# A change to a kernel

A Trainium2 kernel in Tile. Each change is traced through the code before it is run; then its result is given, and at the end why.

## The inputs

From the reference program:

~~~python
D_MODEL = 1024
BATCH = 1
SEQ = 1024
DEPTH = 1
DEC_BATCH = 1
DEC_SEQ = 512
PAST_LEN = 128
EPS = 1e-6
HEAD_DIM = D_MODEL // 16
N_HEADS = 12
DILATED_GROUPS = ((128, 1), (512, 4), (2048, 16))
HEADS_PER_GROUP = N_HEADS // len(DILATED_GROUPS)
ATTN_WIDTH = N_HEADS * HEAD_DIM
ATTN_OUT_WIDTH = HEADS_PER_GROUP * HEAD_DIM
NUM_BUCKETS = 32
MAX_DISTANCE = 1024
NEG_INF = -1e30
D_HYENA = 3 * D_MODEL // 4
SHORT_CONV = 3
FILTER_BANDS = 16
FILTER_EMB = 1 + 2 * FILTER_BANDS
FILTER_HIDDEN = 64
DECAY_TARGET = 1e-2
FAST_DECAY_PCT = 0.3
SLOW_DECAY_PCT = 1.5
N_BRANCHES = 2
D_FF = 4 * D_MODEL
IN_PROJ_WIDTH = 3 * D_HYENA + 3 * ATTN_WIDTH + N_BRANCHES * D_MODEL
kernel_name = 'hyena_dilated_attn_encoder'
~~~

The reference program's inputs, by name, type and shape:

~~~text
x_prompt: float32 [1, 1024, 1024]
x_sample: float32 [1, 512, 1024]
c_prompt: float32 [1, 1024]
c_sample: float32 [1, 1024]
rel_bias: float32 [32, 12]
ada_w: float32 [1, 1024, 6144]
ada_b: float32 [1, 6144]
norm1_g: float32 [1, 1024]
w_in: float32 [1, 1024, 6656]
conv_w: float32 [1, 3, 2304]
conv_b: float32 [1, 2304]
filt_w1: float32 [1, 33, 64]
filt_b1: float32 [1, 64]
filt_w2: float32 [1, 64, 64]
filt_b2: float32 [1, 64]
filt_w3: float32 [1, 64, 64]
filt_b3: float32 [1, 64]
filt_freq: float32 [1, 64]
filt_w_out: float32 [1, 64, 1536]
hyena_d: float32 [1, 768]
q_norm_g: float32 [1, 12, 64]
k_norm_g: float32 [1, 12, 64]
w_hy_br: float32 [1, 768, 1024]
w_at_br: float32 [1, 256, 1024]
w_out: float32 [1, 1024, 1024]
norm2_g: float32 [1, 1024]
w_up: float32 [1, 1024, 4096]
w_down: float32 [1, 4096, 1024]
~~~

## The kernel

This version passes the check below. Parts that the changes do not touch are left out, as marked.

~~~python
import math
from contextlib import ExitStack
import numpy as np
import concourse.bacc as bacc
import concourse.bass as bass
import concourse.tile as tile
from concourse import mybir
from concourse.bass_utils import run_bass_kernel_spmd
F32 = mybir.dt.float32
F32R = mybir.dt.float32r
AF = mybir.ActivationFunctionType
ALU = mybir.AluOpType
AX = mybir.AxisListType
D = 1024
LA, LB = 1024, 512
DH = 768
NB, HEADS = 32, 12
EPS = 1e-6
MASK = -1e30
P16 = 16
LN_EXP, TRIG, SIGMOID = "natural_log_exp_and_others", "trig_and_small", "sigmoid_and_others"
MAGIC = 12582912.0
TWO_PI = 2.0 * math.pi
PI_C1 = 6.28125
PI_C2 = float(np.float32(TWO_PI - PI_C1))
PI_LIM = 3.1415925
BIAS = ((1, 191, 1, 384), (4, 255, 1, 512), (16, 127, 2, 256), (16, 127, 4, 256))
def _lin(a, b, n):
    f = np.float32
    step = (np.arange(n - 1, dtype=f) / f(n - 1)).astype(f)
    out = (f(a) * (f(1) - step) + f(b) * step).astype(f)
    return np.concatenate([out, [f(b)]]).astype(f)
def _bucket(rel):
    half, exact = NB // 2, NB // 4
    n = np.abs(rel)
    ret = np.where(rel > 0, half, 0)
    large = exact + (np.log(np.maximum(n, 1).astype(np.float32) / np.float32(exact))
                     / np.float32(math.log(1024 / exact)) * np.float32(half - exact)).astype(np.int32)
    large = np.minimum(large, half - 1)
    return ret + np.where(n < exact, n, large)
def _feats(L):
    f = np.float32
    t = _lin(0.0, 1.0, L)[:, None]
    bands = _lin(1e-4, 15, 16)[None, :]
    w = (f(TWO_PI) * np.arange(L, dtype=f)[:, None] / f(L)).astype(f)
    a = (bands * w).astype(f)
    return np.concatenate([t, np.cos(a), -np.sin(a)], axis=-1).astype(f), t
def _filter_consts(L):
    Q = 2 * L // 32
    J = Q // 4
# ... lines 51 to 63 left out
def _dft_consts():
    p = np.arange(32)
    def col(pv, r):
        ri, kp = r // 16, r % 16
        if ri == 0:
            return np.cos(2 * np.pi * pv * kp / 32)
        if kp == 0:
            return np.cos(np.pi * pv)
        return -np.sin(2 * np.pi * pv * kp / 32)
# ... lines 73 to 75 left out
    for r in range(32):
        for q in range(4):
# ... lines 78 to 81 left out
            c = col(p[:16], r)
            ib[q, r, :, q] = c if kp == 0 else 2 * c
    return (f1k.reshape(128, 128), f1u.reshape(128, 128), ib.reshape(128, 64))
def _stage2(L):
    N = 2 * L
    Q = N // 32
# ... lines 88 to 123 left out
    for m in (fw, bw):
        m = m.reshape(ntile // 4, 4, 128, 128).transpose(0, 2, 1, 3)
        out.append(np.ascontiguousarray(m, dtype=np.float32))
    return out
def _onehots():
    rel = np.arange(-64, 65)
    out = []
    for d, zero, step, W in BIAS:
# ... lines 132 to 137 left out
        m[32, ~ok] = MASK
        out.append(m)
    return np.concatenate(out, axis=1)
def _consts():
# ... lines 142 to 154 left out
    for gi in range(3):
        for hh in range(2):
            for f in range(128):
                pick[4 * gi + 2 * hh + f // 64::12, 2 * gi + hh, f] = 1.0
    c = {"c_sq": sq, "c_spread": spread, "c_onehot": _onehots(), "c_pick": pick.reshape(24, 768)}
    for n, L in (("a", LA), ("b", LB)):
# ... lines 161 to 163 left out
def _cols(v, n):
    return np.asarray(v).reshape(n, 128).T
def _layout(i):
# ... lines 167 to 170 left out
    a["cc"] = np.concatenate([i["c_prompt"], i["c_sample"]], axis=0)
    a["cct"] = np.concatenate([a["cc"], np.zeros((30, D), np.float32)]).reshape(32, 8, 128).transpose(2, 1, 0).reshape(128, 256)
    a["ada"] = i["ada_w"][0][:, 2048:].T.reshape(32, 128, D)
    def tiles(w, kt):
        n = w.shape[1] // 128
        return w.reshape(kt, 128, n, 128).transpose(2, 1, 0, 3).reshape(n, 128, kt * 128)
    a["ada1"] = i["ada_w"][0][:, :2048].reshape(4, 2, 128, 2, 4, 256).transpose(4, 0, 2, 1, 3, 5).reshape(4, 4, 128, 1024)
    w = i["w_in"][0]
    z = tiles(w[:, :2304], 8)
    order = [m for c in range(6) for m in (6 + c, 12 + c, c)]
    a["w_z"] = z[order]
    qk = tiles(w[:, 2304:2304 + 1536], 8)
    a["w_qk"] = qk[[m for g in range(3) for m in (2 * g, 2 * g + 1, 6 + 2 * g, 7 + 2 * g)]]
    a["w_v"] = tiles(w[:, 3840:4608], 8)
    g = tiles(w[:, 4608:], 8)
    a["w_g"] = g[[m for c in range(8) for m in (c, 8 + c)]]
    a["w_hy"] = tiles(i["w_hy_br"][0], 6)
    t = tiles(i["w_at_br"][0].reshape(2, 2, 64, D).transpose(1, 0, 2, 3).reshape(256, D), 2)
    a["w_at"] = t.reshape(2, 4, 128, 256).transpose(0, 2, 1, 3).reshape(2, 128, 1024)
    a["w_o"] = tiles(i["w_out"][0], 8)
    a["w_up"] = tiles(i["w_up"][0], 8)
    wd = i["w_down"][0].reshape(8, 4, 128, 4, 2, 128)
    a["w_dn"] = wd.transpose(0, 3, 2, 4, 1, 5).reshape(32, 128, 1024)
    cw = i["conv_w"][0].reshape(3, 18, 128)[:, order]
    cb = i["conv_b"][0].reshape(18, 128)[order]
    def dup(x):
        return np.concatenate([x, x])[:, None]
    parts = [
        _cols(i["ada_b"][0], 48), _cols(i["norm1_g"][0], 8), _cols(i["norm2_g"][0], 8),
        cw.transpose(2, 0, 1).reshape(128, 54), cb.T,
        _cols(i["q_norm_g"][0].reshape(-1), 6), _cols(i["k_norm_g"][0].reshape(-1), 6),
        dup(i["filt_b1"][0]), dup(i["filt_b2"][0]), dup(i["filt_b3"][0]), dup(i["filt_freq"][0]),
    ]
    a["pp"] = np.concatenate(parts, axis=1)
    def bd(w):
        k, n = w.shape
        m = np.zeros((2 * k, 2 * n), w.dtype)
        m[:k, :n] = w
        m[k:, n:] = w
        return m
    fw = np.zeros((128, 384 + DH), np.float32)
    fw[:66, :128] = bd(i["filt_w1"][0])
    fw[:, 128:256] = bd(i["filt_w2"][0])
    fw[:, 256:384] = bd(i["filt_w3"][0])
    wo = i["filt_w_out"][0]
    fw[:64, 384:] = wo[:, :DH]
    fw[64:, 384:] = wo[:, DH:]
    a["fw"] = fw
    a["hd"] = i["hyena_d"]
    a["rb"] = i["rel_bias"]
    return {k: np.ascontiguousarray(v) for k, v in a.items()}
class Seq:
    pass
class Side:
    def __init__(self, gen):
        self.gen, self.ready, self.done = gen, 0.0, False
class Unit:
    def __init__(self, chunks, body, ratio=0.5, before=None, after=None):
        self.chunks, self.body, self.ratio, self.before, self.after = chunks, body, ratio, before, after
        self.pool = False
MM = 0.216
RZA = 1.0
RQA = 0.7
RGA = 0.6
RQB = 0.4
RZB = 0.4
RGB = 0.4
RMA = 0.5
RMB = 0.2
LMLP = 4.0
LTAP = 1.2
LRS = 2.0
LSM = 2.5
LEX = 2.0
LPT = 2.0
LADA = 4.0
LRB = 2.5
WT = 2
WS1 = 1
WS2 = 3
WC1 = 2
WMID = 1
WA = 2
CAP = 8.0
CPM = 1000
LLD = 8.0
LY = 6.0
LSI = 0.5
ADAU = 0
G8 = 8
YAU = 12
O6 = 4
GP = 36
POOL = ("qkvB",)
ORD = ((0, 0), (1, 0), (1, 1), (0, 1), (1, 2), (0, 2))
def _program(ctx, tc, d, outs):
    nc = tc.nc
    cp = ctx.enter_context(tc.tile_pool(name="cp", bufs=1))
    wp = ctx.enter_context(tc.tile_pool(name="wp", bufs=2))
    gp = ctx.enter_context(tc.tile_pool(name="gp", bufs=GP))
    sp = ctx.enter_context(tc.tile_pool(name="sp", bufs=4))
    pp_mm = ctx.enter_context(tc.tile_pool(name="pmm", bufs=2, space=bass.MemoryType.PSUM))
    pp_s = ctx.enter_context(tc.tile_pool(name="ps", bufs=4, space=bass.MemoryType.PSUM))
    dp = ctx.enter_context(tc.tile_pool(name="dp", bufs=1, space=bass.MemoryType.DRAM))
    V, A, T, G_ = nc.vector, nc.scalar, nc.tensor, nc.gpsimd
    dma = nc.sync.dma_start
    cnt = [0]
    phase = ["init"]
    def tagged(name, gen):
        while True:
            old, phase[0] = phase[0], name
            try:
                c = next(gen)
            except StopIteration:
                return
            finally:
                phase[0] = old
            yield c
    def nm(s):
        cnt[0] += 1
        return f"{phase[0]}__{s}{cnt[0]}"
    def g(shape=(1024,), dt=F32):
        return gp.tile([128, *shape], dt, tag="g", name=nm("g"))
    def psm():
        return pp_mm.tile([128, 1024], F32, tag="mm", name=nm("mm"))
    def pss():
        return pp_s.tile([128, 512], F32, tag="s", name=nm("s"))
    def pss2():
        return pss().rearrange("p (a b) -> p a b", a=2)
    def dram(shape):
        return dp.tile(list(shape), F32, name=nm("dr"))
    rr = [0]
    def copy(out, in_):
        rr[0] += 1
        if rr[0] % CPM:
            A.copy(out, in_)
        else:
            V.tensor_copy(out, in_)
    held = [None]
    def table(name):
        if held[0] != name:
            A.preload_act_table_set(name)
            held[0] = name
    def split(raw, hi, lo, eng=None):
        A.copy(hi, raw)
        (eng or V).tensor_tensor(lo, raw, hi.bitcast(F32), ALU.subtract)
    clock, bal = [0.0], [0.0]
    sides = []
    def start(name, gen, first=False):
        s = Side(tagged(name, gen))
        sides.insert(0 if first else len(sides), s)
        return s
    def advance(s):
        r = next(s.gen, None)
        if r is None:
            sides.remove(s)
            s.done = True
            return 0.0
        c, lat = r
        clock[0] += c
        s.ready = clock[0] + lat
        return c
    def ready():
        return next((s for s in sides if s.ready <= clock[0]), None)
    def pump(c, ratio):
        clock[0] += c
        bal[0] = min(bal[0] + c * ratio, CAP)
        while bal[0] > 0:
            s = ready()
            if s is None:
                return
            bal[0] -= advance(s)
    def finish(*which):
        for w in which:
            while not w.done:
                s = w if w.ready <= clock[0] else ready()
                if s is None:
                    clock[0] = min(x.ready for x in sides)
                else:
                    advance(s)
    def par(gens, width):
        pend, act = list(gens), []
        end = 0.0
        while pend or act:
            while pend and len(act) < width:
                act.append([pend.pop(0), 0.0])
            k = next((a for a in act if a[1] <= clock[0]), None)
            if k is None:
                yield 0.0, min(a[1] for a in act) - clock[0]
                continue
            r = next(k[0], None)
            if r is None:
                act.remove(k)
                continue
            k[1] = clock[0] + r[0] + r[1]
            end = max(end, k[1])
            yield r[0], 0.0
        yield 0.0, max(end - clock[0], 0.0)
    def wdma(u):
        u.raw = []
        for i, (src, n) in enumerate(u.chunks):
            raw = g() if i else wp.tile([128, 1024], F32, tag="wraw", name=nm("wr"))
            dma(raw[:, :n], src)
            u.raw.append(raw)
    def wsplit(u):
        u.w = []
        for i, (src, n) in enumerate(u.chunks):
            if i:
                hi, lo = g(dt=F32R), g(dt=F32R)
            else:
                hi = wp.tile([128, 1024], F32R, tag="whi", name=nm("wh"))
                lo = wp.tile([128, 1024], F32R, tag="wlo", name=nm("wl"))
            split(u.raw[i][:, :n], hi[:, :n], lo[:, :n], G_ if u.pool else None)
            u.w.append((hi, lo))
        del u.raw
    def stream(units, first=0):
        n = len(units)
        for i, (name, u) in enumerate(units):
            if i < first:
                continue
# ... lines 391 to 402 left out
    csq = cp.tile([128, 514], F32, name="csq")
    ident, ones, f1k = (csq[:, 128 * n:128 * n + 128] for n in range(3))
    ibm = csq[:, 384:448]
    indh, indn = csq[:, 448:480], csq[:, 480:512]
    sel = csq[:, 512:514]
    spread = cp.tile([128, 4, 128], F32R, name="spread")
    f1uh, f1ul = (cp.tile([128, 128], F32R, name=n) for n in ("f1uh", "f1ul"))
    prm = cp.tile([128, 152], F32, name="prm")
    dma(prm, d["pp"])
    adab, n1g, n2g = prm[:, 0:48], prm[:, 48:56], prm[:, 56:64]
    cw, cb = prm[:, 64:118], prm[:, 118:136]
    gq, gk = prm[:, 136:142], prm[:, 142:148]
    fb, fr = prm[:, 148:151], prm[:, 151:152]
    gq8 = cp.tile([128, 6], F32, name="gq8")
    V.tensor_scalar(gq8, gq, 0.125, None, ALU.mult)
    fwt = cp.tile([128, 384], F32, name="fwt")
    def csq_load():
        dma(csq, d["c_sq"])
    def spread_load():
        t = g((640,))
        dma(t, d["c_spread"])
        V.tensor_copy(spread, t[:, 0:512].rearrange("p (a b) -> p a b", a=4))
        return t[:, 512:640]
    def consts_load(f1u):
        dma(fwt, d["fw"][:, 0:384])
        split(f1u, f1uh, f1ul)
    SA, SB = Seq(), Seq()
    for S, n, L, idx in ((SA, "a", LA, 0), (SB, "b", LB, 1)):
        S.n, S.N, S.L, S.idx = n, n.upper(), L, idx
        S.nch = L // 512
        S.Q = L // 16
        S.J = S.Q // 4
        S.nt = S.Q // 4
        S.tiles = L // 128
        S.od = (1, 4, L // 128)
        S.x = d["x" + n]
        S.out = outs[idx]
        S.feats, S.decay = d["c_feats_" + n], d["c_decay_" + n]
        S.fw, S.bw = d["c_fw_" + n], d["c_bw_" + n]
        S.q, S.k, S.v, S.vT, S.rq, S.O, S.st, S.wait = {}, {}, {}, {}, {}, {}, {}, {}
    class Feat:
        def __init__(self, S, dt=F32):
            self.S, self.dt, self.t = S, dt, {}
        def __call__(self, k):
            per = 1024 // self.S.L
            if k // per not in self.t:
                self.t[k // per] = g((per, self.S.L), self.dt)
            return self.t[k // per][:, k % per, :]
    ada = cp.tile([128, 2, 48], F32, name="adam")
    modA = cp.tile([128, 2, 2, 8], F32, name="modA")
    def mod(S, sec, m):
        c = sec * 8 + m
        return ada[:, S.idx, c:c + 1]
    cct = cp.tile([128, 256], F32, name="cct")
    def silu_cols():
        sg = g((256,))
        dma(cct, d["cct"])
        table(SIGMOID)
        A.activation(sg, cct, AF.Sigmoid)
        table(LN_EXP)
        V.tensor_tensor(cct, cct, sg, ALU.mult)
    def ada_load(qt):
        wts = []
        for k2 in range(4):
            wt = g((2, 512))
            w = dma(wt, d["ada1"][qt, k2].rearrange("p (a b) -> p a b", a=2))
            wts.append(wt)
        return wts, w.ins
    def ada_first(wts):
        ps = pss()
        for k in range(8):
            cg = 32 * (k % 4)
            T.matmul(ps[cg:cg + 32], cct[:, 32 * k:32 * k + 32], wts[k // 2][:, k % 2], start=k < 4, stop=k >= 4)
        return ps
    def ada_cols(qt, ps):
        av = ada.rearrange("p i (s h m) -> p i h s m", h=4, m=2)
        bv = adab.rearrange("p (s h m) -> p h s m", h=4, m=2)
        rows = g((512,))
        A.copy(rows, ps)
        po = pss()
        for m in range(4):
            mm = T.matmul(po[:, 2 * m:2 * m + 2], rows[:, 128 * m:128 * m + 128], sel, start=True, stop=True)
        pv = po[:, :8].rearrange("p (s m i) -> p i s m", s=2, i=2)
        for i in range(2):
            V.tensor_tensor(av[:, i, qt, 0:2], pv[:, i], bv[:, qt, 0:2], ALU.add)
        ada_scale(0, 2 * qt, 2)
        return mm.ins
    def ada_rest():
        csl = [g((1024,)) for _ in range(2)]
        for i in range(2):
            sg = g((1024,))
            dma(csl[i], d["cc"][i:i + 1].broadcast_to([128, 1024]))
            table(SIGMOID)
            A.activation(sg, csl[i], AF.Sigmoid)
            V.tensor_tensor(csl[i], csl[i], sg, ALU.mult)
        wt = []
        def load(c):
            t = g((1024,))
            dma(t, d["ada"][c - 16])
            wt.append(t)
        load(16)
        yield 0.0, 5.0
# ... lines 505 to 512 left out
        ada_scale(1)
    def ada_scale(n, k0=0, nk=8):
        gg = (n1g, n2g)[n]
        sc = 8 * (1, 4)[n] + k0
        for i in range(2):
            V.scalar_tensor_tensor(modA[:, n, i, k0:k0 + nk], ada[:, i, sc:sc + nk], 1.0, gg[:, k0:k0 + nk],
                                   ALU.add, ALU.mult)
    def rsqrt(a, y, t):
        table(LN_EXP)
        A.activation(y, a, AF.Ln)
        A.activation(y, y, AF.Exp, scale=-0.5)
        V.tensor_tensor(t, a, y, ALU.mult)
        V.scalar_tensor_tensor(t, t, -0.5, y, ALU.mult, ALU.mult)
        V.scalar_tensor_tensor(y, t, 1.5, y, ALU.add, ALU.mult)
    def row_rsqrt(src, col, ng):
        pq = pss()
        for c in range(ng):
            T.matmul(pq[32 * c:32 * c + 32, :256], col, src[:, 256 * c:256 * c + 256], start=True, stop=True)
        return (yield from row_root(pq, ng))
    def row_root(pq, ng):
        n = 32 * ng
        w = g((3, 256))
        a, y, t = (w[:n, i] for i in range(3))
        V.tensor_scalar(a, pq[:n, :256], EPS, None, ALU.add)
        yield 0.43, LRS
        rsqrt(a, y, t)
        wr = g((2, 256), F32R)
        split(y, wr[:n, 0], wr[:n, 1])
        yield 0.0, LRB
        return wr
    def row_spread(wr, b, ng):
        n = 32 * ng
        ps = pss()
        for c in (2 * b, 2 * b + 1):
            for p in range(2):
                T.matmul(ps[:, 256 * (c % 2):256 * (c % 2) + 256], spread[:n, c], wr[:n, p],
                         start=p == 0, stop=p == 1)
        return ps
    def square_sum(S, x, k):
        if k == 0:
            S.ss = g((S.L,))
            A.activation(S.ss, x, AF.Square)
        else:
            sq = g((S.L,))
            A.activation(sq, x, AF.Square)
            G_.tensor_tensor(S.ss, S.ss, sq, ALU.add)
    def norm_first(S, x):
        L, ng = S.L, 2 * S.nch
        pq = pss()
        for k in range(8):
            sq = g((L,))
# ... lines 564 to 567 left out
        gen = row_root(pq, ng)
        while True:
            try:
                next(gen)
# ... lines 572 to 575 left out
        for c in range(S.nch):
            (V.tensor_copy, A.copy)[c % 2](y[:, 512 * c:512 * c + 512], row_spread(wr, c, ng))
        yield y
    def norm_scale(S, x, y, n, ks):
        us = [g((S.L,)) for _ in ks]
        for k, u in zip(ks, us):
            V.scalar_tensor_tensor(u, x(k), modA[:, n, S.idx, k:k + 1], y, ALU.mult, ALU.mult)
        return us
    def norm_shift(S, us, n, hi, lo, ks):
        for k, u in zip(ks, us):
            A.activation(hi(k), u, AF.Identity, bias=mod(S, 3 * n, k))
        for k, u in zip(ks, us):
            V.scalar_tensor_tensor(lo(k), u, mod(S, 3 * n, k), hi(k).bitcast(F32), ALU.add, ALU.subtract)
    def norm_tiles(S, x, y, n, hi, lo, ks):
        norm_shift(S, norm_scale(S, x, y, n, ks), n, hi, lo, ks)
    def norm(S, x, n, hi, lo, summed=False):
        L = S.L
        if not summed:
# ... lines 594 to 596 left out
            yield 0.0, 3.0
        wr = yield from row_rsqrt(S.ss, indn, 2 * S.nch)
        S.ss = None
        y = g((L,))
        for c in range(S.nch):
            copy(y[:, 512 * c:512 * c + 512], row_spread(wr, c, 2 * S.nch))
        yield 0.43 * S.nch, 1.0
        for k in range(0, 8, 2):
# ... lines 605 to 609 left out
    def mm3(S, ps, w, xh, xl, kt, woff=0):
        wh, wl = w
        for k in range(kt):
            sl = slice(woff + 128 * k, woff + 128 * k + 128)
            for p, (ww, xx) in enumerate(((wh, xh), (wh, xl), (wl, xh))):
                for c in range(S.nch):
                    T.matmul(ps[:, 512 * c:512 * c + 512], ww[:, sl], xx(k)[:, 512 * c:512 * c + 512],
                             start=k == 0 and p == 0, stop=k == kt - 1 and p == 2)
            if k % 2 or S.nch == 2:
                yield 3 * MM * (2 if S.nch == 2 else 2)
    def filt_gen(S):
        L, J, Q, nt = S.L, S.J, S.Q, S.nt
        ncol = 32 * J
        S.spec = [dram((128, nt, 256)) for _ in range(3)]
# ... lines 624 to 668 left out
        yield from par([filt_third(S, th, sall, fwo) for th in range(3)], 1)
    def filt_third(S, th, sall, fwo):
        J, nt = S.J, S.nt
# ... lines 672 to 674 left out
        hd = sp.tile([1, 256], F32, tag="hd", name=nm("hd"), bufs=1)
# ... lines 676 to 695 left out
        def stage1(jg):
            st = g((4, 256))
            for jp in range(2):
                ps = pss2()
                for jj in range(2):
                    T.matmul(ps[:, jj], f1k, k2[jg][:, 2 * jp + jj], start=True, stop=True)
                copy(st[:, 2 * jp:2 * jp + 2], ps)
                yield 0.9, 0.0
            del k2[jg]
            dma(s1[4 * jg:4 * jg + 4].rearrange("j p c -> p j c"), st)
        yield from par([taps(jg) for jg in range(J // 4)], WT)
# ... lines 707 to 710 left out
        rn = sp.tile([128, 256], F32, tag="rn", name=nm("rn"), bufs=2)
# ... lines 712 to 717 left out
        yield from par([stage1(jg) for jg in list(range(1, J // 4 - 1)) + [0]], WS1)
# ... lines 719 to 732 left out
        yield from par([stage2(eg) for eg in range(nt // 4)], WS2)
        yield 0.0, 3.0
    def cmat(src, eg):
        cm = wp.tile([128, 4, 128], F32, tag="cm", name=nm("cm"), bufs=4)
        dma(cm, src[eg])
        return cm
    def stage2_load(S, s1, eg):
        Q, nt = S.Q, S.nt
        nl = 64 // Q
        v = s1.rearrange("j p c -> (j p) c").rearrange("(q r l e) c -> r l q e c", q=Q, r=2, l=nl, e=nt)
        t = g((4, 256))
        for r in range(2):
            for l in range(nl):
                p0 = 64 * r + Q * l
                dma(t[p0:p0 + Q], v[r, l][:, 4 * eg:4 * eg + 4])
        return t
    def conv_gen(S, th):
        J, Q, nt, L = S.J, S.Q, S.nt, S.L
# ... lines 751 to 774 left out
        yield from par([stage1(jg) for jg in range(J // 4)], WC1)
# ... lines 776 to 780 left out
        def middle(eg):
# ... lines 782 to 806 left out
            for ep in range(2):
                ps = pss2()
                for ee in range(2):
                    T.matmul(ps[:, ee], cb_[:, 2 * ep + ee], y[:, 2 * ep + ee], start=True, stop=True)
                copy(so[:, 2 * ep:2 * ep + 2], ps)
                yield 0.9, 0.0
            for r in range(2):
                for l in range(nl):
                    p0 = 64 * r + Q * l
                    dma(v2[r, l][:, 4 * eg:4 * eg + 4], so[p0:p0 + Q])
        yield from par([middle(eg) for eg in range(nt // 4)], WMID)
        yield 0.0, 3.0
        bt = []
        v3 = s2.rearrange("(j q) r c -> (q r) j c", q=4)
        for jg in range(J // 4):
            t = g((4, 256))
            dma(t, v3[:, 4 * jg:4 * jg + 4])
            bt.append(t)
        yield 0.0, 4.0
        for cc in range(2):
            ct = 2 * th + cc
            x0 = g((L,))
            dma(x0, S.x0[ct])
            yo = g((L,))
            for jh in range(J // 8):
                ps = pss().rearrange("c (p q) -> c p q", p=16)
                for j8 in range(8):
                    j = 8 * jh + j8
                    T.matmul(ps[:, :, 4 * j8:4 * j8 + 4], bt[j // 4][:, j % 4, 128 * cc:128 * cc + 128], ibm,
                             start=True, stop=True)
                xv = x0.rearrange("c (p h q) -> c p h q", p=16, q=32)[:, :, jh]
                yv = yo.rearrange("c (p h q) -> c p h q", p=16, q=32)[:, :, jh]
                V.tensor_tensor(yv, ps, xv, ALU.mult)
                yield 1.8, 0.0
            dma(S.yhy[ct], yo)
    def zhy_unit(S, ct, m, ratio):
        L = S.L
        i = 3 * ct + m
        def body(ws):
            if i == 0:
                S.x0 = [dram((128, L)) for _ in range(6)]
                S.yhy = [dram((128, L)) for _ in range(6)]
                S.uv = {}
            ps = psm()
            yield from mm3(S, ps, ws[0], S.uh, S.ul, 8)
            t = g((L,))
            A.activation(t, ps[:, :L], AF.Identity, bias=cb[:, i:i + 1], scale=cw[:, 18 + i:19 + i])
            V.scalar_tensor_tensor(t[:, 1:L], ps[:, 0:L - 1], cw[:, i:i + 1], t[:, 1:L], ALU.mult, ALU.add)
            V.scalar_tensor_tensor(t[:, 0:L - 1], ps[:, 1:L], cw[:, 36 + i:37 + i], t[:, 0:L - 1], ALU.mult, ALU.add)
            if m == 0:
                S.x1 = t
            elif m == 1:
                uv = g((L,))
                V.tensor_tensor(uv.rearrange("c (h p q) -> c p h q", p=16, q=4),
                                t.rearrange("c (p h q) -> c p h q", p=16, q=4),
                                S.x1.rearrange("c (p h q) -> c p h q", p=16, q=4), ALU.mult)
                S.uv.setdefault(ct // 2, []).append(uv)
                S.x1 = None
            else:
                dma(S.x0[ct], t)
        return Unit([(d["w_z"][i], 1024)], body, ratio)
    def q_unit(S, gi, f, ratio):
        L, dil, nt = S.L, S.od[gi], S.tiles
        def body(ws):
            if f == 0:
                S.q[gi] = Feat(S)
                S.rq[gi] = sp.tile([128, 4, 8], F32, tag=f"rq{S.n}{gi}", name=nm("rq"), bufs=1)
                S.wait[gi] = 0
            ps = psm()
            yield from mm3(S, ps, ws[0], S.uh, S.ul, 8)
            pv = ps[:, :L].rearrange("p (s r) -> p r s", r=dil)
            sq = g((L,))
            A.activation(sq.rearrange("p (r s) -> p r s", r=dil), pv, AF.Square)
            A.activation(S.q[gi](f).rearrange("p (r s) -> p r s", r=dil), pv, AF.Copy,
                         scale=gq8[:, 2 * gi + f:2 * gi + f + 1])
            S.wait[gi] += 1
            def post():
                yield 0.0, 2.5
                nq = L // 4
                pq = pss()
                for c in range(4):
                    T.matmul(pq[32 * c:32 * c + 32, :nq], indh, sq[:, nq * c:nq * c + nq], start=True, stop=True)
                sm = g((nq,))
                copy(sm[:, :nq], pq[:, :nq])
                yield 0.0017 * nq, 0.5
                pq = pss()
                for h in range(nq // 128):
                    T.transpose(pq[:, 128 * h:128 * h + 128], sm[:, 128 * h:128 * h + 128], ident)
                n2 = 2 * nt
                a = sp.tile([128, 16], F32, tag="sma", name=nm("sma"), bufs=2)
                y = sp.tile([128, 16], F32, tag="smy", name=nm("smy"), bufs=2)
                t = sp.tile([128, 16], F32, tag="smt", name=nm("smt"), bufs=2)
                V.tensor_scalar(a[:, :n2].rearrange("p (c h f) -> p c h f", c=4, f=2),
                                pq[:, :nq].rearrange("p (h c f) -> p c h f", c=4, f=32)[:, :, :, 0:2],
                                EPS, None, ALU.add)
                yield 0.0009 * nq, LRS
                rsqrt(a[:, :n2], y[:, :n2], t[:, :n2])
                V.tensor_copy(S.rq[gi][:, f:4:2, :nt].rearrange("p h i -> p i h"),
                              y[:, :n2].rearrange("p (i h) -> p i h", h=2))
                S.wait[gi] -= 1
                yield 0.0, 0.0
            start("qkv" + S.N, post(), True)
        return Unit([(d["w_qk"][4 * gi + f], 1024)], body, ratio)
    def k_unit(S, gi, f, ratio):
        L, dil = S.L, S.od[gi]
        def body(ws):
            if f == 0:
                S.k[gi] = Feat(S)
            ps = psm()
            yield from mm3(S, ps, ws[0], S.uh, S.ul, 8)
            raw, sq = g((L,)), g((L,))
            A.activation(sq, ps[:, :L], AF.Square)
            A.activation(raw, ps[:, :L], AF.Copy, scale=gk[:, 2 * gi + f:2 * gi + f + 1])
            S.wait[gi] += 1
            def post():
                yield 0.0, 2.5
                ng = 2 * S.nch
                wr = yield from row_rsqrt(sq, indh, ng)
                for c in range(S.nch):
                    cs = slice(512 * c, 512 * c + 512)
                    ps = row_spread(wr, c, ng)
                    V.tensor_tensor(S.k[gi](f).rearrange("p (r s) -> p s r", r=dil)[:, cs.start // dil:cs.stop // dil],
                                    raw[:, cs].rearrange("p (s r) -> p s r", r=dil),
                                    ps.rearrange("p (s r) -> p s r", r=dil), ALU.mult)
                yield 0.43 * S.nch, 0.0
                yield 0.0, 2.0
                S.wait[gi] -= 1
            start("qkv" + S.N, post(), True)
        return Unit([(d["w_qk"][4 * gi + 2 + f], 1024)], body, ratio)
    def v_unit(S, gi, f, ratio):
        L, dil, nt = S.L, S.od[gi], S.tiles
        if gi == 0:
            vt = [(0, 64)] + [(64 + 128 * i, 128) for i in range(nt - 1)] + [(L - 64, 64)]
        else:
            vt = [(128 * i, 128) for i in range(nt)]
        def post():
            yield 0.0, 2.5
            vT = S.vT.pop(gi)
            for i0 in range(0, len(vt), 4):
                vo = g((4, 256))
                for i1 in range(i0, min(i0 + 4, len(vt)), 2):
                    pair = vt[i1:i1 + 2]
                    ps = pss2()
                    for a_, (t0, n) in enumerate(pair):
                        for h in range(2):
                            T.transpose(ps[:n, a_, 128 * h:128 * h + 128], vT(h)[:, t0:t0 + n], ident)
                    o = i1 - i0
                    if all(n == 128 for _, n in pair):
                        copy(vo[:, o:o + len(pair)], ps[:, :len(pair)])
                    else:
                        for a_, (t0, n) in enumerate(pair):
                            copy(vo[:n, o + a_], ps[:n, a_])
                    for a_, (t0, n) in enumerate(pair):
                        S.v[gi].append((t0, n, vo[:, o + a_]))
                    yield 0.5, 0.0
            S.wait[gi] -= 1
            yield 0.0, 0.0
        def body(ws):
            if f == 0:
                S.v[gi] = []
                S.vT[gi] = Feat(S)
            ps = psm()
            yield from mm3(S, ps, ws[0], S.uh, S.ul, 8)
            copy(S.vT[gi](f).rearrange("p (r s) -> p r s", r=dil), ps[:, :L].rearrange("p (s r) -> p r s", r=dil))
            if f == 1:
                S.wait[gi] += 1
                start("qkv" + S.N, post(), True)
        return Unit([(d["w_v"][2 * gi + f], 1024)], body, ratio)
    def att_gen(S, gi):
        L, dil, nt = S.L, S.od[gi], S.tiles
        per = L // dil
        while S.wait[gi]:
            yield 0.0, 1.0
        O = Feat(S)
        st = sp.tile([128, 8, 8], F32, tag=f"st{S.n}{gi}", name=nm("st"), bufs=1)
        x0, bias = bias_load(S, gi)
        q, kx, rq, vts = S.q.pop(gi), S.k.pop(gi), S.rq.pop(gi), S.v.pop(gi)
        yield 0.0, 4.0
        def chain(i, hh):
            n0 = 128 * i
            if gi == 0:
                k0, k1 = max(0, n0 - 64), min(L, n0 + 192)
            else:
                k0 = n0 // per * per
                k1 = min(k0 + per, n0 + 192)
            nk = k1 - k0
            pieces = [(t0 - k0, min(n, k1 - t0), vv) for t0, n, vv in vts if k0 <= t0 < k1]
            np_ = len(pieces)
            ps = pss2()
            s = sp.tile([128, 2, 256], F32, tag="sc", name=nm("sc"), bufs=4)
            for f in range(2):
                T.matmul(ps[:, f, :nk], q(f)[64 * hh:64 * hh + 64, n0:n0 + 128],
                         kx(f)[64 * hh:64 * hh + 64, k0:k1], start=True, stop=True)
            for f in range(2):
                h = 2 * f + hh
                o = (k0 - n0 + 64, k0 - n0 + 128, 0)[gi] - x0
                V.scalar_tensor_tensor(s[:, f, :nk], ps[:, f, :nk], rq[:, 2 * hh + f, i:i + 1],
                                       bias[h][:, o:o + nk], ALU.mult, ALU.add)
            V.tensor_reduce(st[:, i, 2 * hh:2 * hh + 2], s[:, :, :nk], AX.X, ALU.max, negate=True)
            yield 0.0034 * nk, LSM
            table(LN_EXP)
            for f in range(2):
                sl = 2 * hh + f
                A.activation(s[:, f, :nk], s[:, f, :nk], AF.Exp, bias=st[:, i, sl:sl + 1],
                             accum_out=st[:, i, 4 + sl:5 + sl])
            yield 0.0, LEX
            pt = pss().rearrange("p (a b) -> p a b", a=4)
            pT = sp.tile([128, 4, 128], F32, tag="pT", name=nm("pT"), bufs=3)
            for f in range(2):
                for j, (o, n, _) in enumerate(pieces):
                    T.transpose(pt[:n, f * np_ + j], s[:, f, o:o + n], ident)
            if all(n == 128 for _, n, _ in pieces):
                copy(pT[:, :2 * np_], pt[:, :2 * np_])
            else:
                for j, (o, n, _) in enumerate(pieces):
                    copy(pT[:n, j:2 * np_:np_], pt[:n, j:2 * np_:np_])
            yield 0.22 * np_, LPT
            po = pss()
            for j, (o, n, vv) in enumerate(pieces):
                for f in range(2):
                    h = 2 * f + hh
                    T.matmul(po[64 * f:64 * f + 64, :128], vv[:n, 64 * h:64 * h + 64], pT[:n, f * np_ + j],
                             start=j == 0, stop=j == np_ - 1)
            t0 = n0 % per * dil + n0 // per
            copy(O(hh)[:, t0:t0 + 127 * dil + 1:dil], po[:, :128])
            yield 0.25 * np_, 0.0
        yield from par([chain(i, hh) for i in range(nt) for hh in range(2)], WA)
        S.O[gi], S.st[gi] = O, st
    def natural(S, gi, dt):
        dil, nt = S.od[gi], S.tiles
        m = S.L // dil // 128
        w = dt.rearrange("(h s r) c -> h s r c", h=m, r=dil)
        return [(slice(h, nt, m), w[h]) for h in range(m)]
    def combine_gen(S):
        L, nt = S.L, S.tiles
        st = {0: S.st[0]}
        for gi in (1, 2):
            dt = dram((L, 8))
            for ts_, v in natural(S, gi, dt):
                dma(v, S.st[gi][:, ts_])
            st[gi] = dt
        yield 0.0, 3.0
        for gi in (1, 2):
            t = sp.tile([128, 8, 8], F32, tag=f"nat{gi}", name=nm("nat"), bufs=1)
            dma(t[:, :nt], st[gi].rearrange("(i p) c -> p i c", p=128))
            st[gi] = t
        yield 0.0, 3.0
        m = sp.tile([128, 8, 4], F32, tag="cm_m", name=nm("cmm"), bufs=1)
        V.tensor_tensor(m[:, :nt], st[0][:, :nt, 0:4], st[1][:, :nt, 0:4], ALU.min)
        V.tensor_tensor(m[:, :nt], m[:, :nt], st[2][:, :nt, 0:4], ALU.min)
        den = sp.tile([128, 8, 4], F32, tag="cm_d", name=nm("cmd"), bufs=1)
        t = sp.tile([128, 8, 4], F32, tag="cm_t", name=nm("cmt"), bufs=1)
        w = sp.tile([128, 8, 12], F32, tag="cm_w", name=nm("cmw"), bufs=1)
        al = sp.tile([128, 8, 24], F32R, tag="cm_a", name=nm("cma"), bufs=1)
        for gi in range(3):
            wg = w[:, :nt, 4 * gi:4 * gi + 4]
            V.tensor_tensor(wg, m[:, :nt], st[gi][:, :nt, 0:4], ALU.subtract)
            table(LN_EXP)
            A.activation(wg, wg, AF.Exp)
            V.tensor_tensor(t[:, :nt] if gi else den[:, :nt], wg, st[gi][:, :nt, 4:8], ALU.mult)
            if gi:
                V.tensor_tensor(den[:, :nt], den[:, :nt], t[:, :nt], ALU.add)
        V.reciprocal(den[:, :nt], den[:, :nt])
        for gi in range(3):
            wg = w[:, :nt, 4 * gi:4 * gi + 4]
            V.tensor_tensor(wg, wg, den[:, :nt], ALU.mult)
        V.tensor_copy(al[:, :nt, 0:12], w[:, :nt])
        V.tensor_tensor(al[:, :nt, 12:24], w[:, :nt], al[:, :nt, 0:12].bitcast(F32), ALU.subtract)
        pick = g((6, 128), F32R)
        nc.gpsimd.dma_start(pick[:24], d["c_pick"].rearrange("p (a b) -> p a b", a=6))
        yield 0.0, 5.0
        aT = g((L,), F32R)
        for b in range(S.nch):
            pt = pss()
            for i in range(4):
                T.transpose(pt[:24, 128 * i:128 * i + 128], al[:, 4 * b + i].bitcast(F32), ident)
            copy(aT[:24, 512 * b:512 * b + 512], pt[:24])
            yield 0.45, 0.0
        yield 0.0, 1.5
        S.yath, S.yatl = Feat(S, F32R), Feat(S, F32R)
        for hh in range(2):
            for b in range(S.nch):
                cs = slice(512 * b, 512 * b + 512)
                for gi in range(3):
                    ps = pss()
                    T.matmul(ps, pick[:24, 2 * gi + hh], aT[:24, cs], start=True, stop=True)
                    o = S.O[gi](hh)[:, cs]
                    V.tensor_tensor(o, ps, o, ALU.mult)
                y = S.O[0](hh)[:, cs]
                G_.tensor_tensor(y, y, S.O[1](hh)[:, cs], ALU.add)
                G_.tensor_tensor(y, y, S.O[2](hh)[:, cs], ALU.add)
                split(y, S.yath(hh)[:, cs], S.yatl(hh)[:, cs])
                yield 0.65, 2.0
        S.O, S.st = {}, {}
    bias_d = []
    def bias_setup():
        rb = sp.tile([33, 12], F32, tag="rb", name="rb", bufs=1)
        dma(rb[0:32], d["rb"])
        V.memset(rb[32:33], 1.0)
        off = 0
        for bi, (_, _, _, W) in enumerate(BIAS):
            gi = min(bi, 2)
            oh = g((W,))
            dma(oh[:33], d["c_onehot"][:, off:off + W])
            yield 0.0, 3.0
            ps = pss()
            T.matmul(ps[0:4, :W], rb[:, 4 * gi:4 * gi + 4], oh[:33], start=True, stop=True)
            ev = g((512,))
            copy(ev[0:4, :W], ps[0:4, :W])
            dv = dram((4, W))
            dma(dv, ev[0:4, :W])
            dt = dram((129, 4, W))
            dma(dt[0:128], dv.unsqueeze(0).broadcast_to([128, 4, W]))
            bias_d.append(dt.rearrange("p h w -> (p h w)"))
            off += W
            yield 0.9, 0.0
    def bias_load(S, gi):
        bi = gi if gi < 2 else 2 + S.idx
        W = BIAS[bi][3]
        x0, nk = (128, 128) if gi == 1 and S.L == 512 else (0, W - 128)
        per = 1024 // max(nk, 256)
        out = []
        for h in range(4):
            if h % per == 0:
                t = g((per, nk))
            o, row = h * W + 127, 4 * W - 1
            sk = bias_d[bi][o:o + 128 * row].rearrange("(p w) -> p w", w=row)
            dma(t[:, h % per], sk[:, x0:x0 + nk])
            out.append(t[:, h % per])
        return x0, out
    def gate_unit(S, m, ratio):
        def body(ws):
            if m == 0:
                S.gt = [dram((128, S.L)) for _ in range(16)]
            ps = psm()
            yield from mm3(S, ps, ws[0], S.uh, S.ul, 8)
            t = g((S.L,))
            copy(t, ps[:, :S.L])
            dma(S.gt[m], t)
            if m == 15:
                S.uh = S.ul = None
        return Unit([(d["w_g"][m], 1024)], body, ratio)
    def load_y(S):
        S.yh, S.yl = Feat(S, F32R), Feat(S, F32R)
        for k in range(6):
            t = g((S.L,))
            dma(t, S.yhy[k])
            yield 0.0, 3.0
            split(t, S.yh(k), S.yl(k))
    def load_gate(S, m):
        gs = []
        for b in range(2):
            t = g((S.L,))
            dma(t, S.gt[2 * m + b])
            gs.append(t)
        return gs
    def mix_unit(S, m, ratio, before=None):
        L = S.L
        def body(ws):
# ... lines 1166 to 1176 left out
            ps = psm()
            yield from mm3(S, ps, ws[0], S.yh, S.yl, 6)
            V.tensor_tensor(gs[0], ps[:, :L], gs[0], ALU.mult)
            ps = psm()
            yield from mm3(S, ps, S.wat, S.yath, S.yatl, 2, woff=256 * (m % 4))
            V.tensor_tensor(gs[1], ps[:, :L], gs[1], ALU.mult)
            G_.tensor_tensor(S.mx(m), gs[0], gs[1], ALU.add)
# ... lines 1184 to 1190 left out
        if m % 4 == 0:
            ch.append((d["w_at"][m // 4], 1024))
        return Unit(ch, body, ratio, before)
    def out_unit(S, m, ratio, keep):
        L = S.L
# ... lines 1196 to 1211 left out
    def up_unit(S, n, ratio=0.5, after=None):
        L = S.L
# ... lines 1214 to 1227 left out
    def down_unit(S, gr, mp, ratio=0.5):
        L = S.L
        def body(ws):
            hs = [S.hid[4 * gr + k] for k in range(4)]
            for m2 in range(2):
                m = 2 * mp + m2
                ps = psm()
                yield from mm3(S, ps, ws[0], lambda k: hs[k][0], lambda k: hs[k][1], 4, woff=512 * m2)
                V.scalar_tensor_tensor(S.h(m), ps[:, :L], mod(S, 5, m), S.h(m), ALU.mult, ALU.add)
                if gr == 7:
                    dma(S.out[m], S.h(m))
            if mp == 3:
                for k in range(4):
                    del S.hid[4 * gr + k]
        return Unit([(d["w_dn"][4 * gr + mp], 1024)], body, ratio)
    def ff_units(S, ratio=0.5, after=None):
        us = [up_unit(S, n, ratio) for n in range(4)]
        for gr in range(8):
            if gr < 7:
                us.append(up_unit(S, 4 * gr + 4, ratio))
            us += [down_unit(S, gr, mp, ratio) for mp in range(4)]
            if gr < 7:
                us += [up_unit(S, n, ratio, after if n == 31 else None) for n in range(4 * gr + 5, 4 * gr + 8)]
        return us
    def feats(S):
        S.uh, S.ul = Feat(S, F32R), Feat(S, F32R)
    def prep(S):
        x = Feat(S)
        for k in range(8):
            dma(x(k), S.x[k])
        feats(S)
        yield 0.0, 4.0
        yield from norm(S, x, 0, S.uh, S.ul)
    def seq(*gens):
        for gen in gens:
            yield from gen
    units = []
    def add(name, us):
        units.extend((name, u) for u in us)
        for u in us:
            u.pool = name in POOL
        return us
    H = {}
    def qkv_a(gi):
        us = add("qkvA", [q_unit(SA, gi, 0, RQA), q_unit(SA, gi, 1, RQA), k_unit(SA, gi, 0, RQA),
                          k_unit(SA, gi, 1, RQA), v_unit(SA, gi, 0, RQA), v_unit(SA, gi, 1, RQA)])
        def b0():
            H["bias"] = start("bias", bias_setup())
        def att():
            finish(H["bias"])
            H["attA", gi] = start("attA", att_gen(SA, gi))
        if gi == 0:
            us[0].before = b0
        us[-1].after = att
    def zhy_a(th):
        us = add("zhyA", [zhy_unit(SA, ct, m, RZA) for ct in (2 * th, 2 * th + 1) for m in range(3)])
        def conv():
            if th == 0:
                finish(H["filtA"])
            start("convA", conv_gen(SA, th))
        us[-1].after = conv
# ... lines 1289 to 1291 left out
    def g0():
        H["ada"] = start("ada", ada_rest())
    us[ADAU].before = g0
    def g8():
        finish(H["attA", 1])
        H["normB"] = start("normB", prep(SB), True)
    us[G8].before = g8
    def q0():
        finish(H["attA", 2], H["normB"])
        H["combA"] = start("combineA", combine_gen(SA))
        H["filtB"] = start("filtB", filt_gen(SB))
    for gi in range(3):
# ... lines 1304 to 1307 left out
        def att(gi=gi):
            H["attB", gi] = start("attB", att_gen(SB, gi))
# ... lines 1310 to 1312 left out
        def conv(th=th):
            finish(H["filtB"])
            H["convB", th] = start("convB", conv_gen(SB, th))
        us[-1].after = conv
    us = add("gateB", [gate_unit(SB, m, RGB) for m in range(16)])
    def yA():
        finish(H["combA"])
        H["yA"] = start("mixA", load_y(SA), True)
# ... lines 1321 to 1324 left out
    def o0():
        finish(H["ada"])
        finish(*(H["attB", gi] for gi in range(3)))
        H["combB"] = start("combineB", combine_gen(SB))
    us[0].before = o0
    def o6():
        finish(*(H["convB", th] for th in range(3)), H["combB"])
        H["yB"] = start("mixB", load_y(SB), True)
# ... lines 1333 to 1336 left out
    def n2A():
        feats(SA)
        H["n2A"] = start("normA", norm(SA, SA.h, 1, SA.uh, SA.ul, True))
    us[1].before = n2A
    def n2B():
        def run():
            SB.h = Feat(SB)
            for k in range(8):
                dma(SB.h(k), SB.hd[k])
            feats(SB)
            yield 0.0, 4.0
            yield from norm(SB, SB.h, 1, SB.uh, SB.ul, True)
        H["n2B"] = start("normB", run())
# ... lines 1350 to 1370 left out
        ps = ada_first(loads[0][0])
# ... lines 1372 to 1375 left out
        def products(i):
            for _ in range(2):
                next(bodies[i], None)
# ... lines 1379 to 1402 left out
def build(arrays):
    nc = bacc.Bacc("TRN2", target_bir_lowering=False, num_devices=1)
    d = {n: nc.dram_tensor(n, a.shape, mybir.dt.from_np(a.dtype), kind="ExternalInput").ap()
         for n, a in arrays.items()}
    outs = [nc.dram_tensor(n, s, F32, kind="ExternalOutput").ap()
            for n, s in (("out_a", (8, 128, LA)), ("out_b", (8, 128, LB)))]
    with tile.TileContext(nc) as tc:
        with ExitStack() as ctx:
            ctx.enter_context(tc.manual_schedule(engines={mybir.EngineType.Activation}))
            _program(ctx, tc, d, outs)
    return nc
def kernel(**inputs):
    arrays = _layout(inputs)
    nc = build(arrays)
    r = run_bass_kernel_spmd(nc, [arrays], core_ids=[0])
    got = r.results[0]
    ya = np.ascontiguousarray(got["out_a"].reshape(D, LA).T)[None]
    yb = np.ascontiguousarray(got["out_b"].reshape(D, LB).T)[None]
    return ya, yb
~~~

## The check

Each version is built for the chip and then run in the instruction-level simulator with its race detector on. The run must end, and the outputs must be finite and agree with the reference within bounds. A version can fail by a data race, a semaphore race, a deadlock, NaN or inf, wrong values, a read of memory that it has not written, or a refusal by the build. The simulator fills memory that was never written with NaN and refuses most reads of bytes that still belong to an earlier tile. Tile gives a tile its slot at its first write; tiles of one tag take their slots in the order in which the code first writes them, while other ready work may be reordered; a deadlock over slots is found when the kernel is built.

## Change 1, to the kernel above

~~~diff
--- before.py
+++ after.py
@@ -240,12 +240,12 @@
 LMLP = 4.0
 LTAP = 1.2
 LRS = 2.0
-LSM = 2.5
-LEX = 2.0
-LPT = 2.0
+LSM = 4.0
+LEX = 2.5
+LPT = 2.5
 LADA = 4.0
 LRB = 2.5
-WT = 2
+WT = 1
 WS1 = 1
 WS2 = 3
 WC1 = 2
@@ -453,9 +453,10 @@
     def mod(S, sec, m):
         c = sec * 8 + m
         return ada[:, S.idx, c:c + 1]
-    cct = cp.tile([128, 256], F32, name="cct")
+    cs2 = g((2, 256))
+    cct = cs2[:, 0]
     def silu_cols():
-        sg = g((256,))
+        sg = cs2[:, 1]
         dma(cct, d["cct"])
         table(SIGMOID)
         A.activation(sg, cct, AF.Sigmoid)
@@ -982,55 +983,75 @@
         x0, bias = bias_load(S, gi)
         q, kx, rq, vts = S.q.pop(gi), S.k.pop(gi), S.rq.pop(gi), S.v.pop(gi)
         yield 0.0, 4.0
-        def chain(i, hh):
+        def keys(i):
             n0 = 128 * i
             if gi == 0:
                 k0, k1 = max(0, n0 - 64), min(L, n0 + 192)
             else:
                 k0 = n0 // per * per
                 k1 = min(k0 + per, n0 + 192)
-            nk = k1 - k0
-            pieces = [(t0 - k0, min(n, k1 - t0), vv) for t0, n, vv in vts if k0 <= t0 < k1]
-            np_ = len(pieces)
-            ps = pss2()
-            s = sp.tile([128, 2, 256], F32, tag="sc", name=nm("sc"), bufs=4)
-            for f in range(2):
-                T.matmul(ps[:, f, :nk], q(f)[64 * hh:64 * hh + 64, n0:n0 + 128],
-                         kx(f)[64 * hh:64 * hh + 64, k0:k1], start=True, stop=True)
-            for f in range(2):
-                h = 2 * f + hh
-                o = (k0 - n0 + 64, k0 - n0 + 128, 0)[gi] - x0
-                V.scalar_tensor_tensor(s[:, f, :nk], ps[:, f, :nk], rq[:, 2 * hh + f, i:i + 1],
-                                       bias[h][:, o:o + nk], ALU.mult, ALU.add)
-            V.tensor_reduce(st[:, i, 2 * hh:2 * hh + 2], s[:, :, :nk], AX.X, ALU.max, negate=True)
-            yield 0.0034 * nk, LSM
+            return k0, k1, [(t0 - k0, min(n, k1 - t0), vv) for t0, n, vv in vts if k0 <= t0 < k1]
+        def chain(tiles):
+            k = {i: keys(i) for i in tiles}
+            nk = k[tiles[0]][1] - k[tiles[0]][0]
+            np_ = len(k[tiles[0]][2])
+            w = 256 // len(tiles)
+            slots = [(a, f, i) for a, (i, f) in enumerate((i, f) for i in tiles for f in range(2))]
+            ps = [pss().rearrange("p (a b) -> p a b", b=w) for _ in range(2)]
+            s = [sp.tile([128, 512 // w, w], F32, tag="sc", name=nm("sc"), bufs=4) for _ in range(2)]
+            for a, f, i in slots:
+                k0, k1, _ = k[i]
+                for hh in range(2):
+                    T.matmul(ps[hh][:, a, :nk], q(f)[64 * hh:64 * hh + 64, 128 * i:128 * i + 128],
+                             kx(f)[64 * hh:64 * hh + 64, k0:k1], start=True, stop=True)
+            for hh in range(2):
+                for a, f, i in slots:
+                    h, k0 = 2 * f + hh, k[i][0]
+                    o = (k0 - 128 * i + 64, k0 - 128 * i + 128, 0)[gi] - x0
+                    V.scalar_tensor_tensor(s[hh][:, a, :nk], ps[hh][:, a, :nk], rq[:, 2 * hh + f, i:i + 1],
+                                           bias[h][:, o:o + nk], ALU.mult, ALU.add)
+                for b, i in enumerate(tiles):
+                    V.tensor_reduce(st[:, i, 2 * hh:2 * hh + 2], s[hh][:, 2 * b:2 * b + 2, :nk], AX.X, ALU.max,
+                                    negate=True)
+            yield 0.0034 * nk * len(tiles) + 0.3, LSM
             table(LN_EXP)
-            for f in range(2):
-                sl = 2 * hh + f
-                A.activation(s[:, f, :nk], s[:, f, :nk], AF.Exp, bias=st[:, i, sl:sl + 1],
-                             accum_out=st[:, i, 4 + sl:5 + sl])
+            for hh in range(2):
+                for a, f, i in slots:
+                    sl = 2 * hh + f
+                    A.activation(s[hh][:, a, :nk], s[hh][:, a, :nk], AF.Exp, bias=st[:, i, sl:sl + 1],
+                                 accum_out=st[:, i, 4 + sl:5 + sl])
             yield 0.0, LEX
-            pt = pss().rearrange("p (a b) -> p a b", a=4)
-            pT = sp.tile([128, 4, 128], F32, tag="pT", name=nm("pT"), bufs=3)
-            for f in range(2):
-                for j, (o, n, _) in enumerate(pieces):
-                    T.transpose(pt[:n, f * np_ + j], s[:, f, o:o + n], ident)
-            if all(n == 128 for _, n, _ in pieces):
-                copy(pT[:, :2 * np_], pt[:, :2 * np_])
-            else:
-                for j, (o, n, _) in enumerate(pieces):
-                    copy(pT[:n, j:2 * np_:np_], pt[:n, j:2 * np_:np_])
-            yield 0.22 * np_, LPT
-            po = pss()
-            for j, (o, n, vv) in enumerate(pieces):
-                for f in range(2):
-                    h = 2 * f + hh
-                    T.matmul(po[64 * f:64 * f + 64, :128], vv[:n, 64 * h:64 * h + 64], pT[:n, f * np_ + j],
-                             start=j == 0, stop=j == np_ - 1)
-            t0 = n0 % per * dil + n0 // per
-            copy(O(hh)[:, t0:t0 + 127 * dil + 1:dil], po[:, :128])
-            yield 0.25 * np_, 0.0
-        yield from par([chain(i, hh) for i in range(nt) for hh in range(2)], WA)
+            pT = []
+            for hh in range(2):
+                pt = pss().rearrange("p (a b) -> p a b", a=4)
+                pT.append(sp.tile([128, 4, 128], F32, tag="pT", name=nm("pT"), bufs=4))
+                pieces = k[tiles[0]][2]
+                for a, f, i in slots:
+                    for j, (o, n, _) in enumerate(k[i][2]):
+                        T.transpose(pt[:n, a * np_ + j], s[hh][:, a, o:o + n], ident)
+                na = len(slots) * np_
+                if all(n == 128 for _, n, _ in pieces):
+                    copy(pT[hh][:, :na], pt[:, :na])
+                else:
+                    for j, (o, n, _) in enumerate(pieces):
+                        copy(pT[hh][:n, j:na:np_], pt[:n, j:na:np_])
+            yield 0.22 * np_ * len(slots), LPT
+            po = pss().rearrange("p (a b) -> p a b", a=4)
+            for b, i in enumerate(tiles):
+                for hh in range(2):
+                    for j, (o, n, vv) in enumerate(k[i][2]):
+                        for f in range(2):
+                            h = 2 * f + hh
+                            T.matmul(po[64 * f:64 * f + 64, 2 * b + hh], vv[:n, 64 * h:64 * h + 64],
+                                     pT[hh][:n, (2 * b + f) * np_ + j], start=j == 0, stop=j == np_ - 1)
+            for b, i in enumerate(tiles):
+                n0 = 128 * i
+                t0 = n0 % per * dil + n0 // per
+                for hh in range(2):
+                    copy(O(hh)[:, t0:t0 + 127 * dil + 1:dil], po[:, 2 * b + hh])
+            yield 0.45 * np_ * len(tiles) + 0.3, 0.0
+        many = 2 if keys(0)[1] == 128 else 1
+        yield from par([chain(range(i, i + many)) for i in range(0, nt, many)], WA)
         S.O[gi], S.st[gi] = O, st
     def natural(S, gi, dt):
         dil, nt = S.od[gi], S.tiles
~~~

### Trace

1. The hunks in order.
- `LSM`, `LEX`, `LPT` grow, `WT` goes from 2 to 1: trace-time interleaving only.
- `cct` moves from a `cp` tile into `cs2[:, 0]`, and `sg` into `cs2[:, 1]`; `cs2` is one tile of tag "g", shape [128, 2, 256].
- `chain` now handles both `hh` and one or two query tiles: two `pss` score tiles, two "sc" tiles (bufs 4), two `pt`, two "pT" (bufs 3 to 4), one `po` with four column blocks. It runs `WA` = 2 wide.

2. Constants. `WT` = 1 runs `taps` one at a time, which lowers the number of live tiles. The body of `taps` is left out. `stage1` reads `k2[jg]` only after the `par` over all `taps` has ended, so the width does not move that read.

3. `cs2`. `dma(cct, d["cct"])` writes columns 0:256 and gives the tile its slot. The Sigmoid writes `cs2[:, 1]` from `cs2[:, 0]`; the multiply reads both and writes `cct`. Both halves are written before they are read. The only printed later reader is `ada_first`, with `cct[:, 32*k:32*k+32]`, a [128, 32] contiguous slice. Does holding one of 36 "g" slots until the last `ada_first` starve the pool? Each `ada_load` takes 4 slots, so four loads plus `cs2` make 17. The start-up code (lines 1350 to 1402) is left out, so the full count cannot be formed; the printed part stays below 36.

4. SBUF space per partition. `cct` leaves `cp`: 256 × 4 = 1024 bytes freed. "pT" gains one buffer of 4 × 128 × 4 = 2048 bytes. "sc" is [128, 2, 256] or [128, 4, 128], 2048 bytes either way. Net growth is 1024 bytes. The known part: "g" 36 × 4096 = 147456; `wp` 3 × 2 × 4096 + 4 × 2048 = 32768; `cp` about 7.7 KiB; printed `sp` tags about 22 KiB with the new buffer. That is about 206 KiB against about 208 KiB usable by the Trainium skill, "SBUF — State Buffer". In bytes: `cp` = 2056 + 2048 + 1024 + 608 + 24 + 1536 + 384 + 128 = 7808. `sp`: sc 8192, pT 8192, hd 1024, rn 2048, rq 6 × 128 = 768, st 6 × 256 = 1536, sma/smy/smt 384, nat 512, cm_m/d/t 384, cm_w 384, cm_a 768, rb 48 = 24240. Total 212272 against about 212,800, a margin of about 550 bytes before padding and before tags in left-out lines. The old total by the same count was 211248. The printed lines fit, narrowly.

5. The cases of `keys` and `many`.
- A, gi 0: keys(0) = (0, 192), many 1, w 256. Tile 0 has pieces (0,64), (64,128); middle tiles nk 256 with two 128 pieces; tile 7 has k0 832, k1 1024, pieces (0,128), (128,64).
- A, gi 1: per 256, keys(0) = (0, 192), many 1. Even tiles nk 192, pieces 128 and 64; odd tiles nk 256.
- A, gi 2: dil 8, per 128, keys(0) = (0, 128), many 2, w 128, nk 128, np_ 1.
- B, gi 0: as A with nt 4. B, gi 1 and 2: dil 4, per 128, many 2.
With many 2 every tile has the same nk and np_, so taking them from `tiles[0]` is right, and nt (8, 4) is even. `range` supports indexing and `len`.

6. Indices. `slots` gives a = 2b + f. With many 1, `ps[hh]` is [128, 2, 256] and a = f, as before. With many 2 it is [128, 4, 128], a in 0..3. The reduce takes `s[hh][:, 2b:2b+2, :nk]` into `st[:, i, 2hh:2hh+2]`, matching f = 0, 1. The transposes index `a*np_ + j`, at most 3 in both cases; `na` = 4. The uneven copy `j:na:np_` moves only the `:n` partitions written, and the matmul reads `pT[hh][:n, (2b+f)*np_ + j]`, the same cells. The offset `o` and `t0` keep their formulas.

7. Row tiles in one bank. The score matmuls now alternate hh 0 (partitions 0:64) and hh 1 (64:128). The Trainium skill, "PSUM — Partial Sum Buffer", warns that writes from different row tiles into one bank collide. They go to `ps[0]` and `ps[1]`, two live tiles in separate banks, which closes it. In `po` all operands start at partition 0.

8. Written-bits in `po`. The same page states that a starting matmul clears the bits of the whole bank on the quadrants it writes, and that matmuls complete in program order. Order for many 1: hh 0: j0 f0 start (quadrants 0-1), j0 f1 start (2-3), j1 f0, j1 f1 accumulate; only then hh 1 starts in block 1. The hh 0 groups have finished before their bits are cleared, and data stays. With many 2 every matmul starts and stops. The copies follow all matmuls and read blocks that are written on all 128 partitions.

9. Slots of "sc" and "pT". Each chain holds two of each; two chains hold four, equal to bufs. Can two `att_gen` sides run together? `pump` takes the first ready side, and sides are only joined by `finish`, so attA 0 and attA 1, or attB 0 to 2, overlap if one has not ended when the next starts. Then a third chain writes "sc" on VectorE and needs a slot freed by an earlier chain's Exp and transposes, traced later. Its score `ps` tiles (two banks) stay held meanwhile. For its data the earlier chain's Exp waits only on its own reduce. Its `pt` needs a bank of tag "s", bufs 4, first written in code order. With a third chain waiting, two banks are held and two remain. With a fourth also traced before the earlier chain's `pt`, all four banks would be held and the cycle would close. The old code held one "sc" and one bank per chain, so four chains fitted; the new code has no such slack.

10. Is that overlap reached? Per-side length in `clock` units: A gi 0 has 8 chains, 2 wide, each with latencies 4 + 2.5 + 2.5 = 9 plus about 3.3 cost, so about 4 × 12 + 4 = 52. `ORD` places a `zhy` block between attention groups 0, 1 and 2 (two zhy blocks lie between some), and each A unit costs 8 × 1.296 ≈ 10.4, so 12 units give 125 of main clock. That exceeds 52, although `CAP`, the ratios and competing sides slow it. For B a unit costs 4 × 1.296 ≈ 5.2, six units 31. attB 0 has 4 chains, two rounds, about 28, and competes with combA and filtB, which stand earlier in `sides` and take the budget at ratio 0.4: about 12 per group. attB 0 needs about 13 of cost. Overlap with attB 1 is therefore plausible. attB 1 has only 2 chains. A cycle needs all four chains through their first stage within one `LSM` + `LEX` window of 6.5. `ready()` prefers the earlier side, and the order of B units is in left-out lines, so this is possible and not shown.

11. One side alone. Chain X's score banks are released by its VectorE ops; chain Y's likewise. Chain Z starts only after X's generator ends, so X's transposes precede Z's "sc" writes in code. No cycle forms.

12. Weighing. No fault is certain. Possible ones, in order: a slot deadlock from overlapping attention sides (steps 9, 10), then an SBUF refusal on the thin margin (step 4). The riskiest new access is the shared `po` bank, closed by the `hh` loop lying outside the `j` loop with `start=j == 0`. A pass is the forecast, with the deadlock as the main alternative.

Verdict before the run: it passes the check (chance of passing: 62 in 100).

### Result

The version deadlocked.

~~~text
DeadlockException: Deadlock detected!
Tile convB__cm1751_8984 (needed by I-8985, InstDMACopy from kernel.py::738) is waiting for a slot of tag 'cm' of pool 'wp' (bufs=4); all of that tag's slots are held by convB__cm1723_8832, convB__cm1724_8834, filtB__cm1683_8641, filtB__cm1685_8648.
Tile zhyB__wr1699_8719 (needed by I-8720, InstDMACopy from kernel.py::373) is waiting for a slot of tag 'wraw' of pool 'wp' (bufs=2); all of that tag's slots are held by zhyB__wr1616_8308, zhyB__wr1693_8683.
Tile attB__sc1639_8421 (needed by I-8431, InstTensorScalarPtr from kernel.py::1011) is waiting for a slot of tag 'sc' of pool 'sp' (bufs=4); all of that tag's slots are held by attB__sc1626_8330, attB__sc1627_8331, attB__sc1635_8397, attB__sc1636_8398.
Tile attB__s1647_8472 (needed by I-8474, InstMatmult from kernel.py::1031) is waiting for a slot of tag 's' of pool 'ps' (bufs=4); all of that tag's slots are held by attB__s1637_8419, attB__s1638_8420, attB__s1643_8448, attB__s1644_8449.
If the tiles on a line above must be live at the same time, raise bufs= for their tag or give some of them another tag.
  line 1437, in kernel: nc = build(arrays)
  line 1430, in build: with tile.TileContext(nc) as tc:
~~~

## Trying a fix

Step 9, with the overlap of step 10: sc1626/1627 and sc1635/1636 fill "sc", s1637/1638 wait on sc1639, s1643/1644 fill the other banks, so transpose I-8474 lacks s1647. PSUM is full; the repair must keep attention sides apart, two chains live. The cm and wraw lines likely follow.

~~~diff
--- before.py
+++ after.py
@@ -974,9 +974,11 @@
                 start("qkv" + S.N, post(), True)
         return Unit([(d["w_v"][2 * gi + f], 1024)], body, ratio)
+    att_on = [False]
     def att_gen(S, gi):
         L, dil, nt = S.L, S.od[gi], S.tiles
         per = L // dil
-        while S.wait[gi]:
+        while S.wait[gi] or att_on[0]:
             yield 0.0, 1.0
+        att_on[0] = True
         O = Feat(S)
         st = sp.tile([128, 8, 8], F32, tag=f"st{S.n}{gi}", name=nm("st"), bufs=1)
@@ -1053,4 +1055,5 @@
         many = 2 if keys(0)[1] == 128 else 1
         yield from par([chain(range(i, i + many)) for i in range(0, nt, many)], WA)
+        att_on[0] = False
         S.O[gi], S.st[gi] = O, st
     def natural(S, gi, dt):
~~~

With one side in its chains at a time, at most four "sc" and four "pT" tiles are live, equal to bufs, and a third chain's scores come after an earlier chain's transposes in code. The waiting side polls with latency 1.0, so `finish` still advances the holder. Waiting sides keep their q, k and v in tag "g" longer, which could starve that pool. Numeric faults hidden by the deadlock are possible but less likely. Chance of passing: 80 in 100.

The patched version passed the check.

The run confirms that one attention side at a time ends the slot deadlock; the cm and wraw waits went with it, and the feared shortage in tag "g" did not show. The patched version was not run on a chip. `att_on` cures the fault and keeps the paired chains, but gives up the overlap between attention sides, even where one chain of each would fit. The try's "must keep attention sides apart" was too strong: what has to stay bounded is the number of chains that hold "sc" or score banks at once, and a limit on chains over all sides would bound that as well. No such version was run.

## Why change 1 failed

A chain that waits for "sc" must therefore not hold the banks that the chain ahead needs to free its "sc".

`WA = 2` limits chains per side only. Before the change four chains fitted in "sc", so with no more than four open each score bank was released by its VectorE reads before a later `pt` needed it.

On a chip. The build stops while the instructions are being ordered, so no program exists and nothing reaches a chip.

The trace in hindsight. Step 9 described the exact cycle. Step 10 then lowered it to "possible and not shown", and step 12 forecast a pass.

Step 10's own numbers pointed to an overlap, and it rightly called one plausible. Its false step was the window: it asked for all four first stages within 6.5 of clock, but `LSM` + `LEX` is only the least wait before an earlier chain's `pt`. A spent budget, or sides that `ready()` serves first, lengthen it. The change also widened that sum from 4.5 to 6.5. The printed `att(gi=gi)` has no `finish`, and `o0` joins all three attB sides only later. No printed line closed the suspicion, so the deadlock should have led the forecast.

In step 4 the rough figures were low: `sp` is 23.7 KiB, not 22, and the total 207.3 KiB, not 206; the byte sums are right. The space worry was no fault: the patched version has the same tiles and passed.

To carry over. When a change raises the tiles a generator holds in tags it acquires in turn, multiply tiles per chain by the `par` width and by the number of sides that can be open together, and compare with `bufs` for each tag. A tag that runs short may only make a chain wait; a cycle closes, for one, where the waiting chains hold, in another tag, every slot that the chain ahead still needs. If only trace-time clock constants keep the sides from reaching that state, treat the slot cycle as a leading risk.
